# A change to a kernel

A Trainium2 kernel in Tile. Each change is traced through the code before it is run; then its result is given, and at the end why.

## The inputs

From the reference program:

~~~python
D_MODEL = 1024
BATCH = 1
SEQ = 256
DEPTH = 2
HEAD_DIM = 64
A_HEADS = 8
A_KV = 2
B_HEADS = 8
B_KV = 2
C_HEADS = 16
D_FF = 2816
GRID_W = 64
Q_BLOCK = 128
WINDOW = 128
NA_KH = 8
NA_KW = 16
ROPE_THETA = 10000.0
EPS = 1e-6
EVEN_IN = (A_HEADS + 2 * A_KV + B_HEADS + 2 * B_KV) * HEAD_DIM
EVEN_OUT = (A_HEADS + B_HEADS) * HEAD_DIM
ODD_IN = 3 * C_HEADS * HEAD_DIM
ODD_OUT = C_HEADS * HEAD_DIM
NEG_INF = -1e30
DEPTH_2 = 1
N_ATTN_HEADS = 8
ATTN_HEAD_DIM = 64
ATTN_WIDTH = N_ATTN_HEADS * ATTN_HEAD_DIM
N_REC_HEADS = 4
REC_HEAD_DIM = 128
REC_WIDTH = N_REC_HEADS * REC_HEAD_DIM
D_MIX = ATTN_WIDTH + REC_WIDTH
IN_COLS = 3 * ATTN_WIDTH + N_ATTN_HEADS + 4 * REC_WIDTH
CONV_WIDTH = 3
FOX_BLOCK = 128
HGRN_CHUNK = 64
LN_EPS = 1e-5
RMS_EPS = 1e-6
DEEPNORM_ALPHA = (2.0 * DEPTH_2) ** 0.25
DEEPNORM_BETA = (8.0 * DEPTH_2) ** -0.25
_drawn_inputs = setup_inputs
def setup_inputs(seed=0):
    out = dict(first_inputs(seed))
    for name, value in second_inputs(seed + 1).items():
        if name != "x":
            out[name + "_2"] = value
    return out
def setup_inputs(seed=0):
    import zlib
    import numpy as np
    out = dict(_drawn_inputs(seed))
    spreads = {}
    factors = {'a_q_norm': 6.509,
     'a_k_norm': 7.196,
     'b_sink': 8.0,
     'c_rel_bias': 3.087,
     'fox_f_bias_2': 4.666,
     'fox_norm_g_2': 3.433,
     'hgrn_norm_g_2': 6.089,
     'ln_mix_b_2': 2.846,
     'conv_b_2': 8.0,
     'ln_ffn_b_2': 2.737}
    for name, (base, spread) in spreads.items():
        noise = np.random.default_rng([zlib.crc32(name.encode()), seed]).standard_normal(out[name].shape)
        drawn = base * np.exp(spread * noise) if base else spread * noise
        out[name] = __import__('jax').numpy.asarray(drawn.astype(out[name].dtype))
    for name, factor in factors.items():
        out[name] = (out[name] * factor).astype(out[name].dtype)
    return out
~~~

## The kernel

This version passes the check below. Parts that the changes do not touch are left out, as marked.

~~~python
import math
from contextlib import ExitStack, nullcontext
import numpy as np
import concourse.bass as bass
import concourse.tile as tile
from concourse import mybir
from concourse.masks import make_identity
F32 = mybir.dt.float32
F32R = mybir.dt.float32r
AF = mybir.ActivationFunctionType
ALU = mybir.AluOpType
AX = mybir.AxisListType
P = 128
T = 256
D = 1024
DFF = 2816
KD = D // P
KF = DFF // P
BLK = 1024
NSLOT = 23
LOOK = 6
NWB = 5
NRAW = 5
NC1 = 14
NC2 = 7
NDEF = 6
MF = 0
FB = 0
EP = 1
R1 = 1
R2 = 1
P0 = 5
P1 = 16
PM = 2
S1 = 5
B1 = 8
S2 = 5
B2 = 8
COLS = ["ffn1_norm0", "mix_norm0", "ffn2_norm0", "ffn1_norm1", "mix_norm1", "ffn2_norm1",
        "final_norm", "ln_emb_g", "ln_emb_b", "fox_g", "hgrn_g", "ln_mix_g", "ln_mix_b",
        "conv0", "conv1", "conv2", "convb"]
COLW = [8] * 9 + [4, 4, 8, 8] + [44] * 4
COLO = {n: int(sum(COLW[:i])) for i, n in enumerate(COLS)}
NCOL = int(sum(COLW))
def _cols(w, starts, width=P):
    return [w[:, s:s + width] for s in starts]
def _wt(w, c0):
    return w[:, c0:c0 + P].reshape(KD, P, P).transpose(1, 0, 2).reshape(1, P, BLK)
def _ws(w):
    n = w.shape[1]
    assert n == 512
    k = w.shape[0] // P
    return w.reshape(k // 2, 2, P, n).transpose(0, 2, 1, 3).reshape(k // 2, P, BLK)
def _wd(w):
    k, m = w.shape[0] // P, w.shape[1] // P
    t = w.reshape(k, P, m, P).transpose(2, 0, 1, 3).reshape(m * k // 8, 8, P, P)
    return t.transpose(0, 2, 1, 3).reshape(m * k // 8, P, BLK)
def _wo(w):
    h = w.shape[0] // 2
    return np.concatenate([_wd(w[:h]), _wd(w[h:])])
def _ffn_blocks(wg, wu, wd):
    out = []
    for i in range(KF):
        out += [_wt(wg, i * P), _wt(wu, i * P)]
    out.append(_wd(wd))
    return np.concatenate(out)
def stage_blocks(stage, a):
    if stage in ("ffn10", "ffn20", "ffn11", "ffn21"):
        n, l = stage[:4], int(stage[4])
        return _ffn_blocks(a[f"{n}_w_gate"][l], a[f"{n}_w_up"][l], a[f"{n}_w_down"][l])
    if stage == "mix0":
        w, wo = a["even_w_in"][0], a["even_w_out"][0]
        hs = [w[:, i * 64:(i + 1) * 64] for i in range(24)]
        qa, ka, va, qb, kb, vb = hs[:8], hs[8:10], hs[10:12], hs[12:20], hs[20:22], hs[22:24]
        cat = lambda l: np.concatenate(l, axis=1)
        wor = wo.reshape(2, 8, 64, D)[:, HORD].reshape(D, D)
        return np.concatenate([_ws(cat(ka + va + kb + vb)), _ws(cat([qa[i] for i in HORD])),
                               _ws(cat([qb[i] for i in HORD])), _wo(wor)])
    if stage == "mix1":
        w = a["odd_w_qkv"][0]
        out = [_ws(w[:, 2 * D:2 * D + 512]), _ws(w[:, 2 * D + 512:])]
        for t in range(KD):
            out += [_wt(w, t * P), _wt(w, D + t * P)]
        return np.concatenate(out + [_wo(a["odd_w_out"][0])])
    if stage == "mix2":
        w = a["w_in_2"][0]
        qa, ka, va, qr = 0, 512, 1024, 1544
        fr, ir, gr = 2056, 2568, 3080
        out = [_wt(w, qr + t * P) for t in range(4)]
        out += [_wt(w, ka + t * P) for t in range(2)]
        out += [_ws(w[:, fr:fr + 512]), _ws(w[:, ir:ir + 512])]
        out += [_wt(w, ka + t * P) for t in range(2, 4)]
        out += [_wt(w, qa + t * P) for t in range(4)]
        out += [_ws(w[:, va:va + 512]), _ws(w[:, gr:gr + 512])]
        wo = a["w_o_2"][0]
        return np.concatenate(out + [_wo(wo)])
    if stage == "ffn2":
        w, wd = a["w_up_2"][0], a["w_down_2"][0]
        out = []
        for i in range(KF):
            out += [_wt(w, i * P), _wt(w, DFF + i * P)]
        t = np.concatenate([wd[:, c:c + 256].reshape(KF, P, 256) for c in (512, 768)])
        t = t.reshape(KF // 2, 4, P, 256).transpose(0, 2, 1, 3).reshape(KF // 2, P, BLK)
        return np.concatenate(out + [_ws(wd[:, :512]), t])
    raise KeyError(stage)
HORD = [0, 4, 1, 5, 2, 6, 3, 7]
STAGE_NBLK = {"ffn10": 66, "ffn20": 66, "ffn11": 66, "ffn21": 66, "mix0": 20, "mix1": 32, "mix2": 36, "ffn2": 66}
def _rope_tables():
    f = np.float32
    def cs(pos, dim):
        inv = (f(10000.0) ** (-np.arange(0, dim, 2, dtype=f) / f(dim))).astype(f)
        ang = (pos.astype(f)[:, None] * inv[None, :]).astype(f)
        return np.cos(ang).astype(f), np.sin(ang).astype(f)
    pos = np.arange(T)
    cr, sr = cs(pos // 64, 32)
    cc, sc = cs(pos % 64, 32)
    c1, s1 = cs(pos, 64)
    ca = np.concatenate([cr, cr, cc, cc], 1)
    sa = np.concatenate([-sr, sr, -sc, sc], 1)
    cb = np.concatenate([c1, c1], 1)
    sb = np.concatenate([-s1, s1], 1)
    t = np.stack([ca, sa, cb, sb], 1).reshape(2, P, 4 * 64)
    return np.ascontiguousarray(t.transpose(1, 0, 2)).reshape(P, 512)
def _band_mask():
    q, k = np.arange(T)[:, None], np.arange(T)[None, :]
    m = np.where(np.abs(q - k) <= 128, 0.0, -1e30).astype(np.float32)
    return np.ascontiguousarray(m.reshape(2, P, T).transpose(1, 0, 2)).reshape(P, 512)
def mix0_inputs(a):
    sw = np.concatenate([np.arange(16, 32), np.arange(16), np.arange(48, 64), np.arange(32, 48)])
    g = [a["a_q_norm"][0], a["a_q_norm"][0][sw], a["a_k_norm"][0], a["a_k_norm"][0][sw]]
    g = np.concatenate(g + [a["b_sink"][0][HORD]])
    return {"m0tab": np.concatenate([_rope_tables(), _band_mask()], 1),
            "m0row": np.ascontiguousarray(np.broadcast_to(g, (P, g.size)))}
def col_inputs(a):
    c = lambda v: v.reshape(-1, P).T
    return np.ascontiguousarray(np.concatenate([
        c(a["ffn1_norm"][0]), c(a["mix_norm"][0]), c(a["ffn2_norm"][0]),
        c(a["ffn1_norm"][1]), c(a["mix_norm"][1]), c(a["ffn2_norm"][1]),
        c(a["final_norm"]), c(a["ln_emb_g_2"]), c(a["ln_emb_b_2"]),
        c(a["fox_norm_g_2"][0]), c(a["hgrn_norm_g_2"][0]),
        c(a["ln_mix_g_2"][0]), c(a["ln_mix_b_2"][0]),
        c(a["conv_w_2"][0, 0]), c(a["conv_w_2"][0, 1]), c(a["conv_w_2"][0, 2]),
        c(a["conv_b_2"][0])], axis=1))
def mix1_inputs(a):
    c, w = np.arange(64)[:, None], np.arange(64)[None, :]
    cs = np.clip(c - 8, 0, 48)
    m = np.where((w >= cs) & (w < cs + 16), 0.0, -1e30).astype(np.float32)
    mask = np.tile(m, (2, 4))
    q, k = np.arange(T)[:, None], np.arange(T)[None, :]
    ri = k // 64 - q // 64 + 7
    ci = np.clip(k % 64 - q % 64 + 15, 0, 30)
    b = a["c_rel_bias"][0][:, ri, ci].reshape(KD, 2, 2, P, T)
    return {"m1mask": mask, "m1bias": np.ascontiguousarray(b.transpose(0, 3, 1, 2, 4)).reshape(KD, P, BLK)}
LEVELS = [64, 32, 16, 8, 4, 2, 1]
# ... lines 155 to 170 left out
def ffn2_inputs(a):
    return {"f2g": np.ascontiguousarray(a["ln_ffn_g_2"].reshape(1, D)),
            "f2b": np.ascontiguousarray(a["ln_ffn_b_2"].reshape(1, D))}
def host_arrays(a, stages):
    w = np.concatenate([stage_blocks(s, a) for s in stages])
    x = a["x"].reshape(T, KD, P).transpose(2, 1, 0)
    return {"wst": w, "xT": np.ascontiguousarray(x), "cols": col_inputs(a), **mix0_inputs(a), **mix1_inputs(a),
            **mix2_inputs(a), **ffn2_inputs(a)}
class K:
    def __init__(self, tc, ctx, aps, stages):
        self.tc, self.nc, self.aps, self.ctx = tc, tc.nc, aps, ctx
        pool = lambda n, b, **k: ctx.enter_context(tc.tile_pool(name=n, bufs=b, **k))
# ... lines 183 to 193 left out
    def slot(self, name, dt=F32, shape=(P, BLK)):
        t = self.sp.tile([P, BLK], dt, tag="slot", name=name, bufs=NSLOT)
        return t
    def tmp(self, tag, n, bufs=2, dt=F32):
        if n == T:
            return self.tp.tile([P, T], dt, tag="c1", name=tag, bufs=NC1)
        if n == 2 * T:
            return self.tp.tile([P, 2 * T], dt, tag="c2", name=tag, bufs=NC2)
        return self.tp.tile([P, n], dt, tag=tag, name=tag, bufs=bufs)
    def mm_ps(self):
        return self.pp.tile([P, 512], F32, tag="mm", name="mm", bufs=4)
    def six_ps(self):
        self.n6 = (self.n6 + 1) % 6
        return self.sc_ps() if self.n6 >= 4 else self.mm_ps()
    def sc_ps(self):
        return self.pp.tile([P, 512], F32, tag="sc", name="sc", bufs=2)
    def aux_ps(self):
        return self.pp.tile([P, 512], F32, tag="tr", name="aux", bufs=2)
    def load_unit(self, parts=1):
        if self.next_unit >= self.nblk:
            return
        u = self.next_unit
        self.next_unit += 1
        r = self.wp.tile([P, BLK], F32, tag="raw", name="raw", bufs=NRAW)
        n = BLK // parts
        for c in range(0, BLK, n):
            self.nc.sync.dma_start(out=r[:, c:c + n], in_=self.aps["wst"][u][:, c:c + n])
        self.raw[u] = r
    def load_late(self, out, src):
        with self.tc.issue_after(self.first_norm.ins):
            self.nc.gpsimd.dma_start(out=out, in_=src)
    def on_pool(self, b):
        n = b - (self.nblk - STAGE_NBLK["ffn2"])
        return P0 <= n < P1 and n % PM == 0
    def prep(self, parts=1):
# ... lines 229 to 233 left out
        wh = self.wp.tile([P, BLK], F32R, tag="wh", name="wh", bufs=NWB)
        wl = self.wp.tile([P, BLK], F32R, tag="wl", name="wl", bufs=NWB)
# ... lines 236 to 243 left out
    def block(self):
        b = self.cur
        self.cur += 1
        while self.next_prep < min(self.nblk, b + LOOK):
            self.prep()
        return self.ready.pop(b)
    def mm3(self, ps, wh, wl, xh, xl, first, last):
        mm = self.nc.tensor.matmul
        mm(ps, wh, xh, start=first, stop=False)
        mm(ps, wh, xl, start=False, stop=False)
        mm(ps, wl, xh, start=False, stop=last)
    def proj_t(self, ps):
        wh, wl = self.block()
        for k in range(KD):
            s = slice(k * P, (k + 1) * P)
            self.mm3(ps, wh[:, s], wl[:, s], self.xh(k), self.xl(k), k == 0, k == KD - 1)
    def proj_n(self, ps, after=None):
# ... lines 261 to 272 left out
    def mm3n(self, ps, xh, xl, wh, wl, first, last):
        mm = self.nc.tensor.matmul
        mm(ps, xh, wh, start=first, stop=False)
        mm(ps, xh, wl, start=False, stop=False)
        mm(ps, xl, wh, start=False, stop=last)
    def xh(self, k):
        return self.xht[k // 4][:, (k % 4) * T:(k % 4 + 1) * T]
    def xl(self, k):
        return self.xlt[k // 4][:, (k % 4) * T:(k % 4 + 1) * T]
    def x(self, k):
        return self.xt[:, k * T:(k + 1) * T]
    def col(self, n, j):
        o = COLO[n] + j
        return self.cols[:, o:o + 1]
    def setup(self):
        nc = self.nc
        self.xt = self.cp.tile([P, KD * T], F32, name="xt")
        self.cols = self.cp.tile([P, NCOL], F32, name="cols")
# ... lines 291 to 300 left out
        for _ in range(NRAW - 1):
            self.load_unit()
        self.ident = self.cp.tile([P, P], F32, name="ident")
        make_identity(nc, self.ident)
        nident = self.cp.tile([P, P], F32, name="nident")
        nc.vector.tensor_scalar(out=nident, in0=self.ident, scalar1=-1.0, scalar2=None, op0=ALU.mult)
        self.eye = {1.0: self.ident, -1.0: nident}
        self.ones = self.cp.tile([P, P], F32, name="ones")
        nc.vector.memset(self.ones, 1.0)
        self.eps = self.cp.tile([P, 3], F32, name="eps")
# ... lines 311 to 313 left out
    def norm_begin(self):
        self.xht = [self.slot(f"xh{i}", F32R) for i in range(2)]
        self.xlt = [self.slot(f"xl{i}", F32R) for i in range(2)]
# ... lines 317 to 330 left out
    def stat_cols(self, maps):
        ps = self.aux_ps()
        n = len(maps)
        for tt in range(2):
            for i, a in enumerate(maps):
                self.nc.tensor.matmul(ps[:, tt * n + i:tt * n + i + 1], a[:, tt * P:(tt + 1) * P],
                                      self.ones[:, 0:1], start=True, stop=True)
        return ps[:, :2 * n]
    def rsqrt(self, ss, scale, out, eps=0, ln=True):
        nc = self.nc
        n = out.shape[1]
        y, u, t = [self.tmp(f"nw{i}", 16, 3)[:, :n] for i in range(3)]
        nc.scalar.activation(u, ss, AF.Identity, scale=scale, bias=self.eps[:, eps:eps + 1])
        nc.scalar.activation(y, u, AF.Ln)
        self.last_exp = nc.scalar.activation(y, y, AF.Exp, scale=-0.5)
        nc.gpsimd.tensor_tensor(out=t, in0=y, in1=y, op=ALU.mult)
        nc.gpsimd.tensor_tensor(out=t, in0=t, in1=u, op=ALU.mult)
        nc.gpsimd.tensor_scalar(out=t, in0=t, scalar1=-0.5, scalar2=1.5, op0=ALU.mult, op1=ALU.add)
        nc.gpsimd.tensor_tensor(out=out, in0=t, in1=y, op=ALU.mult)
        return out
    def bcast_in(self, cols, sign=(1.0,)):
        dg = self.tmp("dg", len(cols) * T)
        for i, c in enumerate(cols):
            for tt in range(2):
                o = i * T + tt * P
                self.nc.scalar.activation(dg[:, o:o + P], self.eye[sign[i]], AF.Copy, scale=c[:, tt:tt + 1])
        return dg
    def bcast_out(self, dg, name):
        n = dg.shape[1]
        ps = self.aux_ps()
        self.nc.tensor.matmul(ps[:, :n], self.ones, dg, start=True, stop=True)
        out = self.tmp(name, n)
        self.nc.scalar.activation(out, ps[:, :n], AF.Copy)
        return out
    def bcast(self, cols, name):
        return self.bcast_out(self.bcast_in(cols), name)
    def norm_end(self, bcast=True):
        ss = self.stat_cols([self.acc])
        self.rcol = self.rsqrt(ss, 1.0 / D, self.tmp("rc", 2, 2))
        if bcast:
            self.rb = self.bcast([self.rcol], "rb")
    def ln_exp_tables(self):
        with self.tc.issue_after(self.last_act.ins):
            self.nc.scalar.preload_act_table_set("natural_log_exp_and_others")
    def ffn(self, next_gain):
# ... lines 376 to 398 left out
        for j in range(KD):
# ... lines 400 to 412 left out
            else:
                self.trans_tile(j)
    def head_scores(self, qT, kT, sc):
        ps = self.sc_ps().rearrange("p (a b) -> p a b", a=2)
        for qt in range(2):
            self.nc.tensor.matmul(ps[:, qt], qT[:, qt * P:(qt + 1) * P], kT, start=True, stop=True)
        return ps
    def head_exp(self, src, nm, den):
        nc = self.nc
        p = self.tmp("p", 2 * T).rearrange("p (a b) -> p a b", a=2)
        for qt in range(2):
            nc.scalar.activation(p[:, qt], src[:, qt], AF.Exp, bias=nm[:, qt:qt + 1],
                                 accum_out=den[:, qt:qt + 1])
        return p
    def head_norm(self, p, den):
        nc = self.nc
        rd = self.tmp("rd", 2, 3)
        nc.vector.reciprocal(rd, den)
        for qt in range(2):
            nc.vector.tensor_scalar(out=p[:, qt], in0=p[:, qt], scalar1=rd[:, qt:qt + 1],
                                    scalar2=None, op0=ALU.mult)
    def head_T(self, p):
        nc = self.nc
        ps = self.aux_ps().rearrange("p (a b) -> p a b", a=2)
        for qt in range(2):
            for kt in range(2):
                nc.tensor.transpose(ps[:, kt, qt * P:(qt + 1) * P], p[:, qt, kt * P:(kt + 1) * P], self.ident)
        pT = self.tmp("pT", 2 * T).rearrange("p (a b) -> p a b", a=2)
        nc.scalar.activation(pT, ps, AF.Copy)
        return pT
    def head_pv(self, po, pT, v, half):
        for kt in range(2):
            self.nc.tensor.matmul(po[half * 64:half * 64 + 64, :T], v[kt], pT[:, kt],
                                  start=kt == 0, stop=kt == 1)
    def split_tile(self, dh, dl, src):
        self.nc.scalar.activation(dh, src, AF.Copy)
        self.nc.vector.tensor_tensor(out=dl, in0=src, in1=dh.bitcast(F32), op=ALU.subtract)
# ... lines 450 to 471 left out
    def mix0(self, next_gain):
# ... lines 473 to 475 left out
        row = self.ap_.tile([P, 264], F32, tag="m0row", name="m0row", bufs=1)
# ... lines 477 to 486 left out
        CS = lambda n, tt: gq[:, n, tt]
        sink = row[:, 256:264]
        nsink = self.tmp("nsink", 8, 1)
        nc.vector.tensor_scalar(out=nsink, in0=sink, scalar1=-1.0, scalar2=None, op0=ALU.mult)
        def proj(dst, after=None):
            ps = [self.mm_ps() for _ in range(2)]
            for _ in self.proj_n(ps, after):
                pass
            for tt in range(2):
                nc.scalar.activation(dst[:, tt], ps[tt], AF.Copy, scale=self.rcol[:, tt:tt + 1])
        def rms(src, h, tagn):
            ss = self.tmp("ss" + tagn, 2 * h, 1)
            for tt in range(2):
                sq = self.tmp("w2", 512, 2)[:, :h * 64]
                nc.gpsimd.tensor_tensor(out=sq, in0=src[:, tt], in1=src[:, tt], op=ALU.mult)
                nc.vector.tensor_reduce(out=ss[:, tt * h:(tt + 1) * h],
                                        in_=sq.rearrange("p (h d) -> p h d", d=64), axis=AX.X, op=ALU.add)
            rr = self.rsqrt(ss, 1.0 / 64, self.tmp("rr" + tagn, 2 * h, 1))
            for tt in range(2):
                v = src[:, tt].rearrange("p (h d) -> p h d", d=64)
                nc.vector.tensor_tensor(out=v, in0=v, op=ALU.mult,
                                        in1=rr[:, tt * h:(tt + 1) * h].unsqueeze(2).to_broadcast([P, h, 64]))
        def rot(src, dst, h, n, sub):
            for tt in range(2):
                C, S = gq[:, n, tt, 0], gq[:, n, tt, 1]
# ... lines 512 to 519 left out
                SS = S.rearrange("p (g s d) -> p g s d", g=g, s=2).unsqueeze(1).to_broadcast([P, h, g, 2, sub // 2])
# ... lines 521 to 523 left out
                nc.vector.tensor_tensor(out=dst[:, tt], in0=dst[:, tt], in1=t, op=ALU.add)
        def tr(src, c0, dst, scale):
            ps = self.aux_ps().rearrange("p (a b) -> p a b", a=2)
            for tt in range(2):
                nc.tensor.transpose(ps[:, 0, tt * P:(tt + 1) * P], src[:, tt, c0:c0 + P], self.ident)
            nc.scalar.activation(dst, ps[:, 0], AF.Copy, scale=scale)
# ... lines 530 to 533 left out
        kT = self.slot("kT").rearrange("p (n c) -> p n c", n=4)
        qT = [self.slot(f"qT{i}").rearrange("p (n c) -> p n c", n=4) for i in range(2)]
        proj(kv, lambda: self.norm_end(False))
        ka, kb = kv[:, :, 0:128], kv[:, :, 256:384]
# ... lines 538 to 551 left out
        OH = lambda t: oh[t // 4][:, (t % 4) * T:(t % 4 + 1) * T]
        OL = lambda t: ol[t // 4][:, (t % 4) * T:(t % 4 + 1) * T]
        def soft_a(i, ps):
            nm, den = self.tmp("nm", 2, 3), self.tmp("den", 2, 3)
            nc.vector.tensor_reduce(out=nm, in_=ps, axis=AX.X, op=ALU.max, negate=True)
            p = self.head_exp(ps, nm, den)
            self.head_norm(p, den)
            return p
# ... lines 560 to 575 left out
        def head(b, t, half):
            r = slice(64 * half, 64 * half + 64)
            c = 128 + 256 * b + 64 * half
            return lambda: (qT[b][r, t], kT[r, b], [kv[:, kt, c:c + 64] for kt in range(2)], 4 * b + t, half)
        hs = [head(0, t, half) for t in range(4) for half in range(2)]
        for i, _ in enumerate(self.attention(hs, soft_a, OH, OL)):
# ... lines 582 to 587 left out
        for _ in self.out_half(OH, OL, 1, next_gain):
            pass
    def mix1(self, next_gain):
        nc = self.nc
        mask = self.ap_.tile([P, T], F32, tag="m1m", name="m1m", bufs=1)
        self.load_late(mask, self.aps["m1mask"])
        bias = {}
        def load_bias(t):
            b = self.slot("m1b")
            nc.gpsimd.dma_start(out=b, in_=self.aps["m1bias"][t])
            b3 = b.rearrange("p (n k) -> p n k", n=4)
            nc.gpsimd.tensor_tensor(out=b3, in0=b3, in1=mask.unsqueeze(1).to_broadcast([P, 4, T]), op=ALU.add)
            bias[t] = b3
# ... lines 601 to 612 left out
        OH = lambda t: oh[t // 4][:, (t % 4) * T:(t % 4 + 1) * T]
        OL = lambda t: ol[t // 4][:, (t % 4) * T:(t % 4 + 1) * T]
        qk = {}
        def qkproj():
            for t in range(KD):
                q, k = self.tmp("qT", T, 2), self.tmp("kT", T, 2)
                pq = self.mm_ps()[:, :T]
                yield from self.proj_t_steps(pq)
                nc.vector.scalar_tensor_tensor(out=q, in0=pq, scalar=0.125, in1=self.rb,
                                               op0=ALU.mult, op1=ALU.mult)
                pk = self.mm_ps()[:, :T]
                yield from self.proj_t_steps(pk)
                nc.vector.tensor_tensor(out=k, in0=pk, in1=self.rb, op=ALU.mult)
                qk[t] = (q, k)
# ... lines 627 to 642 left out
        def head(t, half):
            r = slice(64 * half, 64 * half + 64)
            c = (2 * t + half) % 8 * 64
            return lambda: (qk[t][0][r], qk[t][1][r], [v[t // 4][:, kt, c:c + 64] for kt in range(2)], t, half)
        main = qkproj()
        for _ in range(4):
# ... lines 649 to 651 left out
        self.interleave(main, att, stop_main=True)
        self.interleave(self.out_half(OH, OL, 0, None), att)
        self.norm_begin()
        for _ in self.out_half(OH, OL, 1, next_gain):
            pass
    def ln_begin(self):
        self.lacc = None
    def ln_tile(self, z, w):
        nc = self.nc
        if self.lacc is None:
            self.lacc = z, w
            return
        acc = self.tmp("lacc", 2 * T, 2)
        for i, v in enumerate((z, w)):
            nc.gpsimd.tensor_tensor(out=acc[:, i * T:i * T + T], in0=v, in1=self.lacc[i], op=ALU.add)
        self.lacc = acc[:, :T], acc[:, T:]
    def ln_end(self, eps, g, b, ndef, SPOS, BPOS):
# ... lines 669 to 671 left out
        with self.tc.manual_schedule(engines={mybir.EngineType.PE}):
# ... lines 673 to 682 left out
            A = self.rsqrt(q, 1.0, self.tmp("lA", 2, 2), eps)
# ... lines 684 to 700 left out
    def ln_apply(self, g, b, tiles):
        nc = self.nc
        for j in tiles:
            x = self.x(j)
            e = nc.gpsimd if j % 2 else nc.vector
            e.tensor_tensor(out=x, in0=self.mb, in1=x, op=ALU.subtract)
            e.tensor_tensor(out=x, in0=x, in1=self.nAb, op=ALU.mult)
            nc.scalar.activation(x, x, AF.Identity, scale=self.col(g, j), bias=self.col(b, j))
            nc.scalar.activation(self.xh(j), x, AF.Copy)
            nc.vector.tensor_tensor(out=self.xl(j), in0=x, in1=self.xh(j).bitcast(F32), op=ALU.subtract)
# ... lines 711 to 723 left out
    def def_tile(self, j, gain):
        nc = self.nc
        o = (j % 3) * 258
        h, l = self.dh[j // 3][:, o:o + T], self.dl[j // 3][:, o:o + T]
        nc.scalar.activation(h, self.x(j), AF.Copy, scale=gain)
        nc.vector.scalar_tensor_tensor(out=l, in0=self.x(j), scalar=gain, in1=h.bitcast(F32),
                                       op0=ALU.mult, op1=ALU.subtract)
    def def_proj(self, i):
        ps = self.six_ps()
        self.dps[i] = ps
        wh, wl = self.block()
        for k in range(KD):
            s = slice(k * P, (k + 1) * P)
            o = (k % 3) * 258
            self.mm3(ps[:, :258], wh[:, s], wl[:, s], self.dh[k // 3][:, o:o + 258],
                     self.dl[k // 3][:, o:o + 258], k == 0, k == KD - 1)
            if k % 2 == 1:
                yield i if k == KD - 1 else None
    def def_out(self, i):
        nc = self.nc
        ps = self.dps.pop(i)
        wb = self.tmp("wgb", 2, 4)
        nc.vector.tensor_copy(wb, ps[:, 256:258])
        v = self.tmp("dv", T)
        nc.vector.scalar_tensor_tensor(out=v, in0=self.mb, scalar=wb[:, 0:1], in1=ps[:, :T],
                                       op0=ALU.mult, op1=ALU.subtract)
        nc.gpsimd.tensor_tensor(out=v, in0=v, in1=self.nAb, op=ALU.mult)
        return v, wb[:, 1:2]
    def trans_tile(self, j):
        nc = self.nc
        if j == 0:
# ... lines 755 to 758 left out
            nc.vector.tensor_tensor(out=self.g2, in0=g, in1=g, op=ALU.mult)
            nc.vector.tensor_scalar(out=self.g2, in0=self.g2, scalar1=1e-5, scalar2=None, op0=ALU.add)
            nc.vector.tensor_tensor(out=self.gg, in0=g, op=ALU.mult,
                                    in1=self.cols[:, COLO["ln_emb_g"]:COLO["ln_emb_g"] + KD])
# ... lines 763 to 769 left out
    def trans(self):
        return self.ln_end(2, "ln_emb_g", "ln_emb_b", 6, S1, B1)
    def mix2(self, first):
        nc = self.nc
        ALPHA = 2.0 ** 0.25
        fa = self.ap_.tile([P, 64], F32, tag="m2fa", name="m2fa", bufs=1)
        self.load_late(fa, self.aps["m2fa"])
        fb = self.ap_.tile([P, 1], F32, tag="m2fb", name="m2fb", bufs=1)
        self.load_late(fb[:8], self.aps["m2fb"])
        tri = self.ap_.tile([P, P], F32, tag="m2tri", name="m2tri", bufs=1)
        self.load_late(tri, self.aps["m2tri"])
        msk = self.ap_.tile([P, BLK], mybir.dt.uint8, tag="m2msk", name="m2msk", bufs=1)
# ... lines 782 to 786 left out
        for tt in range(2):
            pf = self.slot("patf")
            nc.gpsimd.dma_start(out=pf, in_=self.aps["m2pat"][tt])
            pat.append((pf, self.slot("patr", F32R)))
        qrT = self.slot("qrT").rearrange("p (h t) -> p h t", h=4)
        for t in range(4):
            v, b = first[t]
            self.last_act = nc.scalar.activation(qrT[:, t], v, AF.Silu, bias=b)
        fq, fk = [self.slot(n).rearrange("p (h t) -> p h t", h=4) for n in ("fq", "fk")]
        for t in range(2):
            v, b = first[4 + t]
            nc.scalar.activation(fk[:, t], v, AF.Identity, bias=b)
        self.ln_exp_tables()
        with self.tc.issue_after(self.last_act.ins):
            for pf, pr in pat:
                nc.scalar.activation(pr, pf, AF.Copy)
        pat = [pr for _, pr in pat]
        ps = self.aux_ps()
        for k in range(KD):
            nc.tensor.matmul(ps[:8, :T], fa[:, k * 8:(k + 1) * 8], self.x(k), start=k == 0, stop=k == KD - 1)
        nf, na, ng = [self.tmp(n, T, 1)[:8] for n in ("s", "sg", "hp")]
        nc.vector.tensor_scalar(out=nf, in0=ps[:8, :T], scalar1=fb[:8], scalar2=-1.0, op0=ALU.add, op1=ALU.mult)
        nc.vector.scalar_tensor_tensor(out=na, in0=nf, scalar=-1.0, in1=nf, op0=ALU.mult, op1=ALU.min)
        nc.scalar.activation(na, na, AF.Exp)
        nc.scalar.activation(na, na, AF.Ln, bias=1.0)
        nc.vector.scalar_tensor_tensor(out=ng, in0=nf, scalar=0.0, in1=na, op0=ALU.max, op1=ALU.add)
        ncs = self.tmp("t", T, 2)[:8]
        on8 = self.tmp("on8", T, 1)[:8]
        nc.vector.memset(on8, 1.0)
        nc.vector.tensor_tensor_scan(out=ncs, data0=on8, data1=ng, initial=0.0, op0=ALU.mult, op1=ALU.add)
        scr = self.dp.tile([8, T], F32, name="scr")
        nc.gpsimd.dma_start(out=scr, in_=ncs)
        nat = lambda n, dt=F32: self.slot(n, dt).rearrange("p (t c) -> p t c", t=2)
        pf = [self.mm_ps() for _ in range(2)]
        for _ in self.proj_n(pf):
            pass
        f, lf, kr = nat("f"), nat("lf"), nat("kr")
        for tt in range(2):
# ... lines 825 to 835 left out
        for tt in range(2):
            self.split_tile(lh[:, tt], ll[:, tt], lf[:, tt])
        def projn(dst, fn=AF.Copy):
            ps = [self.mm_ps() for _ in range(2)]
            yield from self.proj_n(ps)
            for tt in range(2):
                nc.scalar.activation(dst[:, tt], ps[tt], fn)
        vr = nat("vr")
        for _ in projn(vr):
            pass
        kT = self.slot("kTr").rearrange("p (h t) -> p h t", h=4)
        for h in range(4):
            ps = self.aux_ps()
            for tt in range(2):
                nc.tensor.transpose(ps[:, tt * P:(tt + 1) * P], kr[:, tt, h * P:(h + 1) * P], self.ident)
            nc.scalar.activation(kT[:, h], ps[:, :T], AF.Copy)
        mixn = [self.slot(f"mix{tt}") for tt in range(2)]
        ssr = self.tmp("ssr", 8, 1)
        va = nat("va")
        sg = nat("sgr")
        def main():
            for dst, t, sc in [(fk, 2, 1.0), (fk, 3, 1.0)] + [(fq, t, 0.125) for t in range(4)]:
                ps = self.mm_ps()[:, :T]
                yield from self.proj_t_steps(ps)
                nc.scalar.activation(dst[:, t], ps, AF.Copy, scale=sc)
            yield from projn(va)
        def hgrn():
            for h in range(4):
                E = [self.slot(f"E{tt}").rearrange("p (l t) -> p l t", l=8) for tt in range(2)]
                for tt in range(2):
                    for hf in range(2):
                        ps = self.mm_ps()
                        c = slice(hf * 512, (hf + 1) * 512)
                        hs = slice(h * P, (h + 1) * P)
                        nc.tensor.matmul(ps, lh[:, tt, hs], pat[tt][:, c], start=True, stop=False)
                        nc.tensor.matmul(ps, ll[:, tt, hs], pat[tt][:, c], start=False, stop=True)
                        nc.scalar.activation(E[tt][:, hf * 4:hf * 4 + 4], ps.rearrange("p (l t) -> p l t", l=4), AF.Exp)
                    yield
                k3 = kT[:, h].rearrange("p (t c) -> p t c", t=2)
                q3 = qrT[:, h].rearrange("p (t c) -> p t c", t=2)
                nc.vector.tensor_tensor(out=E[0][:, 7], in0=E[0][:, 7], in1=k3[:, 0], op=ALU.mult)
                nc.vector.tensor_tensor(out=E[1][:, 7], in0=E[1][:, 7], in1=q3[:, 1], op=ALU.mult)
                for l, B in enumerate(LEVELS):
                    for o, src in ((0, k3), (1, q3)):
                        for tt in range(2):
                            v = E[tt][:, l].rearrange("p (n s b) -> p n s b", s=2, b=B)[:, :, o]
                            s = src[:, tt].rearrange("p (n s b) -> p n s b", s=2, b=B)[:, :, o]
                            e = nc.gpsimd if (l * 4 + o * 2 + tt) % 8 < EP else nc.vector
                            e.tensor_tensor(out=v, in0=v, in1=s, op=ALU.mult)
                yield
                A = self.ap_.tile([P, 3, P], F32, tag="A", name="A", bufs=2)
                nc.gpsimd.memset(A, 0.0)
                for l2 in range(4):
                    ps = self.sc_ps().rearrange("p (a b) -> p a b", a=2)
                    for li in range(2):
                        l = 2 * l2 + li
                        for tt in range(2):
                            a, b = (E[tt][:, l], E[tt][:, l]) if l < 7 else (k3[:, tt], q3[:, tt])
                            nc.tensor.matmul(ps[:, li, tt * P:(tt + 1) * P], a, b, start=True, stop=True)
                        nc.vector.copy_predicated(A[:, 0:2], msk[:, l].unsqueeze(1).to_broadcast([P, 2, P]),
                                                  ps[:, li].rearrange("p (t c) -> p t c", t=2))
                    yield
                ps = self.aux_ps()
                nc.tensor.matmul(ps[:, :P], E[0][:, 7], E[1][:, 7], start=True, stop=True)
                nc.scalar.activation(A[:, 2], ps[:, :P], AF.Copy)
                yield
                ps = self.aux_ps()
                hs = slice(h * P, (h + 1) * P)
                nc.tensor.matmul(ps[:, 0:P], A[:, 0], vr[:, 0, hs], start=True, stop=True)
                nc.tensor.matmul(ps[:, P:2 * P], A[:, 2], vr[:, 0, hs], start=True, stop=False)
                nc.tensor.matmul(ps[:, P:2 * P], A[:, 1], vr[:, 1, hs], start=False, stop=True)
                for tt in range(2):
                    o = mixn[tt][:, 512 + h * P:512 + (h + 1) * P]
                    nc.vector.tensor_copy(o, ps[:, tt * P:(tt + 1) * P])
                    jk = self.tmp("jk", P, 2)
                    nc.scalar.activation(jk, ps[:, tt * P:(tt + 1) * P], AF.Square,
                                         accum_out=ssr[:, tt * 4 + h:tt * 4 + h + 1])
                yield
        def mixT(dst, src, gain):
            ps = self.aux_ps()
            for tt in range(2):
                nc.tensor.transpose(ps[:, tt * P:(tt + 1) * P], mixn[tt][:, src * P:(src + 1) * P], self.ident)
            nc.scalar.activation(OH(dst), ps[:, :T], AF.Copy, scale=gain)
            nc.vector.scalar_tensor_tensor(out=OL(dst), in0=ps[:, :T], scalar=gain, in1=OH(dst).bitcast(F32),
                                           op0=ALU.mult, op1=ALU.subtract)
        def hgrn_end(rr):
            for h in range(4):
                for tt in range(2):
                    o = mixn[tt][:, 512 + h * P:512 + (h + 1) * P]
                    nc.vector.scalar_tensor_tensor(out=o, in0=o, scalar=rr[:, tt * 4 + h:tt * 4 + h + 1],
                                                   in1=sg[:, tt, h * P:(h + 1) * P], op0=ALU.mult, op1=ALU.mult)
            for t in range(4):
                mixT(4 + t, 4 + t, self.col("hgrn_g", t))
        kd = self.slot("kd").rearrange("p (h k) -> p h k", h=8)
        kb = [self.slot(f"kb{g}").rearrange("p (h k) -> p h k", h=4) for g in range(2)]
        def fox_bias():
            for g in range(2):
                h = slice(4 * g, 4 * g + 4)
                nc.gpsimd.dma_start(out=kb[g], in_=scr[h, :].partition_broadcast(P))
                t = tri.unsqueeze(1).to_broadcast([P, 4, P])
                nc.gpsimd.tensor_tensor(out=kd[:, h], in0=kb[g][:, :, :P], in1=t, op=ALU.add)
                nc.gpsimd.tensor_tensor(out=kb[g][:, :, P:], in0=kb[g][:, :, P:], in1=t, op=ALU.add)
        den = self.tmp("fden", 16, 1)
        def fox():
            n = 8
            st = {}
            for i in range(n + 3):
                if i < n:
                    r = slice(64 * (i % 2), 64 * (i % 2) + 64)
                    q, k = fq[r, i // 2], fk[r, i // 2]
                    ps = self.sc_ps().rearrange("p (a b) -> p a b", a=2)
                    nc.tensor.matmul(ps[:, 0, :P], q[:, :P], k[:, :P], start=True, stop=True)
                    nc.tensor.matmul(ps[:, 1], q[:, P:], k, start=True, stop=True)
                    nm = self.tmp("nm", 2, 3)
                    mx = self.tmp("mx", 2, 3)
                    for qt, b in enumerate((kd[:, i], kb[i // 4][:, i % 4])):
                        w = b.shape[1]
                        nc.vector.tensor_tensor_reduce(out=ps[:, qt, :w], in0=ps[:, qt, :w], in1=b,
                                                       scale=1.0, scalar=-3e38, op0=ALU.add, op1=ALU.max,
                                                       accum_out=mx[:, qt:qt + 1])
                    nc.vector.tensor_scalar(out=nm, in0=mx, scalar1=-1.0, scalar2=None, op0=ALU.mult)
                    p = self.tmp("p", 2 * T).rearrange("p (a b) -> p a b", a=2)
                    for qt, w in enumerate((P, T)):
# ... lines 959 to 961 left out
                    st[i] = [p, None]
                yield
                j = i - 2
                if 0 <= j < n:
# ... lines 966 to 973 left out
                if 0 <= j < n:
                    p, pT = st.pop(j)
                    if j % 4 == 0:
                        po = self.mm_ps().rearrange("p (t h d) -> p t h d", t=2, h=4)
                    c = slice(j * 64, (j + 1) * 64)
                    nc.tensor.matmul(po[:, 0, j % 4], pT[:, :P], va[:, 0, c], start=True, stop=True)
                    nc.tensor.matmul(po[:, 1, j % 4], pT[:, P:2 * P], va[:, 0, c], start=True, stop=False)
                    nc.tensor.matmul(po[:, 1, j % 4], pT[:, 2 * P:], va[:, 1, c], start=False, stop=True)
                    if j % 4 == 3:
                        g = j // 4
# ... lines 984 to 987 left out
                        for tt in range(2):
# ... lines 989 to 993 left out
                            nc.gpsimd.tensor_tensor(out=sq, in0=o, in1=o, op=ALU.mult)
                            nc.vector.tensor_reduce(out=ss[:, tt * 4:tt * 4 + 4], axis=AX.X, op=ALU.add,
                                                    in_=sq.rearrange("p (h d) -> p h d", h=4))
                        rr = self.rsqrt(ss, 1.0 / 64, self.tmp("frr", 8, 2))
                        for tt in range(2):
                            o3 = mixn[tt][:, g * 256:g * 256 + 256].rearrange("p (h d) -> p h d", h=4)
                            nc.vector.tensor_tensor(out=o3, in0=o3, op=ALU.mult,
                                                    in1=rr[:, tt * 4:tt * 4 + 4].unsqueeze(2).to_broadcast([P, 4, 64]))
                        for t in range(2):
                            mixT(2 * g + t, 2 * g + t, self.col("fox_g", 2 * g + t))
                yield
        oh = [self.slot(f"oh{i}", F32R) for i in range(2)]
        ol = [self.slot(f"ol{i}", F32R) for i in range(2)]
        OH = lambda t: oh[t // 4][:, (t % 4) * T:(t % 4 + 1) * T]
        OL = lambda t: ol[t // 4][:, (t % 4) * T:(t % 4 + 1) * T]
        side = hgrn()
        PEs = lambda f: self.tc.manual_schedule(engines={mybir.EngineType.PE}) if f else nullcontext()
        with PEs(MF & 1):
            if FB == 0:
                fox_bias()
            self.interleave(main(), side, stop_main=True, ratio=R1)
        if FB == 1:
            fox_bias()
        with PEs(MF & 2):
            self.interleave(fox(), side, ratio=R2)
        for _ in projn(sg):
            pass
        rr = self.rsqrt(ssr, 1.0 / P, self.tmp("rrr", 8, 1))
        with self.tc.issue_after(self.last_exp.ins):
            for tt in range(2):
                self.last_act = nc.scalar.activation(sg[:, tt], sg[:, tt], AF.Silu)
        self.ln_exp_tables()
        hgrn_end(rr)
        for _ in self.out_half(OH, OL, 0, None, ALPHA, six=True):
            pass
        self.ln_begin()
        self.def_begin("ln_mix_g", "ln_mix_b")
        for _ in self.out_half(OH, OL, 1, None, None, True):
            pass
        return self.ln_end(1, "ln_mix_g", "ln_mix_b", NDEF, S2, B2)
    def ffn2(self, first):
        nc = self.nc
        hh = [self.slot(f"hh{i}", F32R) for i in range(6)]
        hl = [self.slot(f"hl{i}", F32R) for i in range(6)]
        h = lambda t, k: t[k // 4][:, (k % 4) * T:(k % 4 + 1) * T]
        x2 = [self.slot(f"x2n{i}") for i in range(2)]
        for i in range(KF):
            y = []
            for u in range(2):
                c = u * KF + i
                t = self.tmp("s" if u == 0 else "sg", T)
                if 2 * i + u < len(first):
                    ps, b = first[2 * i + u]
                    nc.scalar.activation(ps, ps, AF.Identity, bias=b)
                else:
                    ps = self.six_ps()[:, :T]
                    self.proj_t(ps)
                nc.scalar.activation(t, ps, AF.Identity, scale=self.col("conv2", c), bias=self.col("convb", c))
                nc.vector.scalar_tensor_tensor(out=t[:, 1:], in0=ps[:, :T - 1], scalar=self.col("conv1", c),
                                               in1=t[:, 1:], op0=ALU.mult, op1=ALU.add)
                nc.vector.scalar_tensor_tensor(out=t[:, 2:], in0=ps[:, :T - 2], scalar=self.col("conv0", c),
                                               in1=t[:, 2:], op0=ALU.mult, op1=ALU.add)
                y.append(t)
            self.last_act = nc.scalar.activation(y[0], y[0], AF.Gelu)
            hp = self.tmp("hp", T)
# ... lines 1059 to 1074 left out
        for gi, (c0, cw) in enumerate(((0, 512), (512, 256), (768, 256))):
            ps = [self.mm_ps()[:, :cw] for _ in range(2)]
            held = []
            for k in range(KF):
# ... lines 1079 to 1082 left out
                w = wh[:, o:o + cw], wl[:, o:o + cw]
                late = gi == 2 and k >= KF - 16
                if late:
                    held.append((k, w))
                for tt in range(1 if late else 2):
                    self.down(ps[tt], h, hh, hl, k, tt, w)
            for tt in range(2):
# ... lines 1090 to 1092 left out
                x = x2[tt][:, c0:c0 + cw]
                nc.vector.tensor_tensor(out=x, in0=ps[tt], in1=x, op=ALU.add)
                nc.vector.bn_stats(out=st[:, tt, gi], in_=x)
                if gi == 2:
                    self.ffn2_out(tt, x2[tt], st[:, tt], gb)
    def ffn2_out(self, tt, x2, st, gb):
# ... lines 1099 to 1107 left out
        for i, c in enumerate(cs):
            x = x2[:, c]
            if i == 2:
                nc.scalar.activation(x, x, AF.Copy, scale=rr)
                nc.gpsimd.tensor_tensor(out=x, in0=x, in1=gb[1][:, c], op=ALU.add)
            else:
                nc.vector.scalar_tensor_tensor(out=x, in0=x, scalar=rr, in1=gb[1][:, c],
                                               op0=ALU.mult, op1=ALU.add)
            if i % 2:
                c = slice(c.stop - 512, c.stop)
                nc.sync.dma_start(out=self.aps["out"][0, tt * P:(tt + 1) * P, c], in_=x2[:, c])
    def down(self, ps, h, hh, hl, k, tt, w):
        s = slice(tt * P, (tt + 1) * P)
        self.mm3n(ps, h(hh, k)[:, s], h(hl, k)[:, s], *w, k == 0, k == KF - 1)
    def proj_t_steps(self, ps):
        wh, wl = self.block()
        for k in range(KD):
            s = slice(k * P, (k + 1) * P)
            self.mm3(ps, wh[:, s], wl[:, s], self.xh(k), self.xl(k), k == 0, k == KD - 1)
            if k % 4 == 3:
                yield
    def out_half(self, oh, ol, half, gain, alpha=None, ln=False, six=False):
        nc = self.nc
        n = 0
        for j in range(KD):
            ps = (self.six_ps() if six else self.mm_ps())[:, :T]
            for k in range(4):
                if n % 8 == 0:
# ... lines 1136 to 1139 left out
                if k % 2 == 1:
                    yield
            x = self.x(j)
            if alpha is not None:
# ... lines 1144 to 1148 left out
            if ln:
# ... lines 1150 to 1152 left out
                self.def_tile(j, self.col("ln_mix_g", j))
    def interleave(self, main, side, stop_main=False, ratio=1):
        live = [main] + [side] * ratio
        while live:
            for g in list(live):
                if g not in live:
                    continue
                try:
                    next(g)
                except StopIteration:
                    live = [o for o in live if o is not g]
                    if g is main and stop_main:
                        return
# ... lines 1166 to 1180 left out
STAGES = ["ffn10", "mix0", "ffn20", "ffn11", "mix1", "ffn21", "mix2", "ffn2"]
def kernel(**inputs):
# ... lines 1183 to 1188 left out
    for n, v in arrays.items():
        aps[n] = nc.dram_tensor(n, v.shape, mybir.dt.from_np(v.dtype), kind="ExternalInput").ap()
    aps["out"] = nc.dram_tensor("out", (1, T, D), F32, kind="ExternalOutput").ap()
# ... lines 1192 to 1197 left out
~~~

## The check

Each version is built for the chip and then run in the instruction-level simulator with its race detector on. The run must end, and the outputs must be finite and agree with the reference within bounds. A version can fail by a data race, a semaphore race, a deadlock, NaN or inf, wrong values, a read of memory that it has not written, or a refusal by the build. The simulator fills memory that was never written with NaN and refuses most reads of bytes that still belong to an earlier tile. Tile gives a tile its slot at its first write; tiles of one tag take their slots in the order in which the code first writes them, while other ready work may be reordered; a deadlock over slots is found when the kernel is built. The race detector takes semaphore waits and drains, with what follows from them, as order. Queue order serves between TensorE's matmuls and transposes, except in the row-tile case below; on another engine it does not order a compute instruction's write after an earlier compute instruction's read, whatever the distance. It also counts as data races, when nothing orders them, two engines on one PSUM bank and 32-partition quadrant, reads included; two matmuls from different row tiles of one tiling mode into one bank and quadrant; and two Pool instructions in which different Q7 cores both read or both write the same 16 partitions, the cores being counted from each operand's start partition. A wait on an engine's compute instruction covers its earlier compute instructions. Most reads of SBUF or PSUM bytes last written under another tensor's name are refused, padding included.

## Change 1, to the kernel above

~~~diff
--- before.py
+++ after.py
@@ -24,11 +24,16 @@
 NC1 = 14
 NC2 = 7
 NDEF = 6
-MF = 0
-FB = 0
+ORD = ["q0", "va", "q1", "k2", "q2", "k3", "q3", "sg"]
+HSC = 0
+FSC = 0
+WM = 10
+WA = 10
+WB = 10
+WF = 10
+SB = 0
+SF = 4
 EP = 1
-R1 = 1
-R2 = 1
 P0 = 5
 P1 = 16
 PM = 2
@@ -89,9 +94,12 @@
         out = [_wt(w, qr + t * P) for t in range(4)]
         out += [_wt(w, ka + t * P) for t in range(2)]
         out += [_ws(w[:, fr:fr + 512]), _ws(w[:, ir:ir + 512])]
-        out += [_wt(w, ka + t * P) for t in range(2, 4)]
-        out += [_wt(w, qa + t * P) for t in range(4)]
-        out += [_ws(w[:, va:va + 512]), _ws(w[:, gr:gr + 512])]
+        for d in ORD:
+            if len(d) == 2 and d[1].isdigit():
+                out.append(_wt(w, (qa if d[0] == "q" else ka) + int(d[1]) * P))
+            else:
+                c = {"va": va, "sg": gr}[d]
+                out.append(_ws(w[:, c:c + 512]))
         wo = a["w_o_2"][0]
         return np.concatenate(out + [_wo(wo)])
     if stage == "ffn2":
@@ -853,14 +861,28 @@
         ssr = self.tmp("ssr", 8, 1)
         va = nat("va")
         sg = nat("sgr")
+        made = {"k0", "k1"}
         def main():
-            for dst, t, sc in [(fk, 2, 1.0), (fk, 3, 1.0)] + [(fq, t, 0.125) for t in range(4)]:
+            for d in ORD:
+                if d == "va":
+                    yield from projn(va)
+                    made.add(d)
+                    continue
+                if d == "sg":
+                    yield from projn(sg)
+                    continue
+                dst, t, sc = (fq if d[0] == "q" else fk), int(d[1]), (0.125 if d[0] == "q" else 1.0)
                 ps = self.mm_ps()[:, :T]
                 yield from self.proj_t_steps(ps)
                 nc.scalar.activation(dst[:, t], ps, AF.Copy, scale=sc)
-            yield from projn(va)
-        def hgrn():
+                made.add(d)
+        hsc = [self.sc_ps, self.mm_ps, self.six_ps][HSC]
+        fsc = [self.sc_ps, self.mm_ps, self.six_ps][FSC]
+        hE, done = {}, []
+        def hgrn_a():
             for h in range(4):
+                while h > len(done) + 1:
+                    yield
                 E = [self.slot(f"E{tt}").rearrange("p (l t) -> p l t", l=8) for tt in range(2)]
                 for tt in range(2):
                     for hf in range(2):
@@ -882,11 +904,19 @@
                             s = src[:, tt].rearrange("p (n s b) -> p n s b", s=2, b=B)[:, :, o]
                             e = nc.gpsimd if (l * 4 + o * 2 + tt) % 8 < EP else nc.vector
                             e.tensor_tensor(out=v, in0=v, in1=s, op=ALU.mult)
+                hE[h] = E
                 yield
+        def hgrn_b():
+            for h in range(4):
+                while h not in hE:
+                    yield
+                E = hE.pop(h)
+                k3 = kT[:, h].rearrange("p (t c) -> p t c", t=2)
+                q3 = qrT[:, h].rearrange("p (t c) -> p t c", t=2)
                 A = self.ap_.tile([P, 3, P], F32, tag="A", name="A", bufs=2)
                 nc.gpsimd.memset(A, 0.0)
                 for l2 in range(4):
-                    ps = self.sc_ps().rearrange("p (a b) -> p a b", a=2)
+                    ps = hsc().rearrange("p (a b) -> p a b", a=2)
                     for li in range(2):
                         l = 2 * l2 + li
                         for tt in range(2):
@@ -910,6 +940,7 @@
                     jk = self.tmp("jk", P, 2)
                     nc.scalar.activation(jk, ps[:, tt * P:(tt + 1) * P], AF.Square,
                                          accum_out=ssr[:, tt * 4 + h:tt * 4 + h + 1])
+                done.append(h)
                 yield
         def mixT(dst, src, gain):
             ps = self.aux_ps()
@@ -940,10 +971,12 @@
             n = 8
             st = {}
             for i in range(n + 3):
+                while i < n and not {f"q{i // 2}", f"k{i // 2}"} <= made or i == 3 and "va" not in made:
+                    yield
                 if i < n:
                     r = slice(64 * (i % 2), 64 * (i % 2) + 64)
                     q, k = fq[r, i // 2], fk[r, i // 2]
-                    ps = self.sc_ps().rearrange("p (a b) -> p a b", a=2)
+                    ps = fsc().rearrange("p (a b) -> p a b", a=2)
                     nc.tensor.matmul(ps[:, 0, :P], q[:, :P], k[:, :P], start=True, stop=True)
                     nc.tensor.matmul(ps[:, 1], q[:, P:], k, start=True, stop=True)
                     nm = self.tmp("nm", 2, 3)
@@ -1006,18 +1039,23 @@
         ol = [self.slot(f"ol{i}", F32R) for i in range(2)]
         OH = lambda t: oh[t // 4][:, (t % 4) * T:(t % 4 + 1) * T]
         OL = lambda t: ol[t // 4][:, (t % 4) * T:(t % 4 + 1) * T]
-        side = hgrn()
-        PEs = lambda f: self.tc.manual_schedule(engines={mybir.EngineType.PE}) if f else nullcontext()
-        with PEs(MF & 1):
-            if FB == 0:
-                fox_bias()
-            self.interleave(main(), side, stop_main=True, ratio=R1)
-        if FB == 1:
-            fox_bias()
-        with PEs(MF & 2):
-            self.interleave(fox(), side, ratio=R2)
-        for _ in projn(sg):
-            pass
+        fox_bias()
+        gens = [[main(), WM, 0], [hgrn_a(), WA, 0], [hgrn_b(), WB, SB], [fox(), WF, SF]]
+        tick = 0
+        while gens:
+            for g in list(gens):
+                if tick < g[2]:
+                    continue
+                g.append(0) if len(g) == 3 else None
+                g[3] += g[1]
+                while g[3] >= 10:
+                    g[3] -= 10
+                    try:
+                        next(g[0])
+                    except StopIteration:
+                        gens.remove(g)
+                        break
+            tick += 1
         rr = self.rsqrt(ssr, 1.0 / P, self.tmp("rrr", 8, 1))
         with self.tc.issue_after(self.last_exp.ins):
             for tt in range(2):
~~~

### Trace

1. Hunks in order.
 - Constants: MF, FB, R1, R2 go; ORD, HSC, FSC, WM, WA, WB, WF, SB, SF come.
 - `stage_blocks("mix2")`: DRAM weight blocks follow ORD.
 - `main`: consumes ORD, sg projection included, and fills the set `made`.
 - `hgrn` splits into `hgrn_a` (tag slot for E, tag mm) and `hgrn_b` (A, tags sc and tr, `mixn`, `ssr`), linked by `hE` and `done`.
 - `fox`: gates on `made`; its scores come from `fsc()`.
 - Driver: four generators in one tick loop; the separate `projn(sg)` is gone.

2. Weight order. Blocks are consumed by `wh, wl = self.block()` in counter order, so the host order must equal the call order. Both sides walk the same ORD: q0, va, q1, k2, q2, k3, q3, sg. "va" and "sg" have non-digit second characters, so they take `_ws`, 4 blocks each. The count is 4+2+8+6+8+8 = 36, matching `"mix2": 36`. Only `main` calls `block()` inside the tick loop; the two hgrn generators and the printed lines of fox do not. `out_half` follows the loop, as its blocks do. The scales 0.125 for q and 1.0 for k are kept.

3. Names. `made`, `hE`, `done`, `hsc`, `fsc` are bound in `mix2` before any generator runs. HSC = FSC = 0 gives `self.sc_ps` for both, as before. The removed constants had their printed uses in the replaced block only. `hgrn_b` rebinds `k3` and `q3` itself, and l = 7 still uses them.

4. Ticks. Weights are 10, so each live generator takes one step per tick, in the order main, a, b, fox, with fox from tick 4.
 - `hgrn_a`, h=0: ticks 0, 1, 2; `hE[0]` is set at tick 2, and b starts the same tick.
 - `hgrn_b`, h=0: four l2 steps in ticks 2-5, `A[:, 2]` at 6, output and `done` at 7.
 - `hgrn_a`, h=1: ticks 3-5. For h=2, `while h > len(done) + 1` holds at 6 and 7 and opens at 8; it runs 8-10. h=3 opens at 14 and runs 14-16.
 - `hgrn_b`: h=1 in 8-13, h=2 in 14-19, h=3 in 20-25.
 Every waiting loop is fed by a generator that does not wait on its waiter beyond this, so tracing ends.

5. Could fox read q, k or va before they are written? The condition parses as `(i < n and not subset) or (i == 3 and "va" not in made)`. Heads 0 and 1 need q0 and k0; k0 and k1 come from `first` before the loop. `made.add(d)` stands after the activation that writes `dst[:, t]`, and va's after its `projn`. The pv step takes j = i-3, so va is first read at i = 3, which the gate guards. Reads are thus emitted after their writes, and Tile's tracked dependencies carry the order.

6. Slot tag, 23 slots: can the second pair of E overrun it? Live at loop start: xh/xl 4, patr 2, qrT 1, fk 1, lh/ll 2 (their allocation is in lines left out; taken as slots), vr 1, kT 1, kd and kb 3, which is 15.
 - Ticks 0-1: E of head 0, 17. Tick 2: fq, 18. Ticks 3-4: E of head 1, 20.
 - E of head 0 is last read at tick 6 by `E[0][:, 7]`. mixn adds 2 at tick 7. va adds 1 once its projection ends; the yields of `proj_n` are not printed.
 - Tick 9: 15 + fq 1 + va 1 + mixn 2 + E 4 = 23 at most. That is exactly the limit.
 - Head 1's E ends at tick 12. Head 3's E raises the count to 22 at tick 15 (`kb[0]` is last read by fox's head 3, before that), which is also the last read of lh, ll and patr. Then 18 remain.

7. Do sg and oh/ol break that? Fox writes only destinations 0-3, so only `oh[0]` and `ol[0]`; `mixT(4 + t` comes after the loop. With 4 steps per `proj_n`, sg is written about tick 20. Head 6 needs q3, made about tick 16, so `j % 4 == 3` first comes at tick 17 or later. 18+2+1 = 21, falling as head 2's E ends at 18. A slower `proj_n` only moves these later. A much quicker one could put sg near tick 14. Would that lock up? The sg write comes after its projection, the last read of the four xh/xl tiles, so their slots could go first. That closes without needing the hidden count.

8. PSUM tag mm, 4 banks. `projn` holds 2 across yields, `po` holds 1 across j = 0..3, and `hgrn_a` uses 1 within a step because the Exp follows before `yield`. `po` starts after va is made, and `hgrn_a` ends about when sg begins; even all together make 2+1+1 = 4. Tag sc: one tile in `hgrn_b`, finished before its `yield`; fox's score tile is consumed in the printed reduce and the exponent lines left out, not kept in `st`. The printed tr tiles are also consumed within a step. At these peaks the code's own order is a feasible allocation order.

9. Weight pool: `b + LOOK` with 6 against NWB = 5 asks for one more than fits. The late `prep` waits for block b's matmuls. Those need xh/xl and the mm tile at the head of its tag, neither of which needs the waiting prep. No new cycle arises from ORD.

10. A, bufs 2: heads run in turn in `hgrn_b`, so no more than one is open at once in code order. The p tiles of fox live for three iterations, against 7 in c2; the two hgrn generators use no c2 tile. jk, nm and mx are short.

11. Races. E is multiplied by Vector and Pool in `hgrn_a` and read by matmuls in `hgrn_b`, under the same tile handles, so dependencies are tracked. Fox's 64-row matmuls start at partition 0 or 64, that is in different row tiles; the Trainium skill's PSUM page requires separation between row tiles sharing a bank. Each head has its own sc tile, both its score matmuls use one row tile, and bank reuse waits for the previous tile's readers. mixn columns differ: fox below 512, hgrn from 512 on.

12. Tail. `ssr` is complete since `hgrn_b` ends before `rsqrt(ssr...)` is emitted. sg holds the raw projection from `projn(sg)` with Copy, then takes Silu once, as before. The added operands keep their engines; no Pool instruction touches PSUM.

13. Forecast: the riskiest new demand is the second E pair, reaching 23 of 23 slots; `while h > len(done) + 1` bounds it, and `hgrn_b` can free E without further slots. The gates in fox close early reads. What stays uncertain is the unprinted yield counts and allocations. No fault follows from the printed lines, so a pass is expected, with a slot deadlock the leading alternative.

Verdict before the run: it passes the check (chance of passing: 81 in 100).

### Result

The version passed the check.

## Why change 1 passed

A near version read memory that it had not written, or went out of bounds:

~~~text
RuntimeError: Attempt to read data for sbuf tensor E1_12706 (id: 1874) accessed memory that's potentially conflicting with
  - dh2_11427 (line 203, 
~~~

From that version to this one:

~~~diff
--- before.py
+++ after.py
@@ -862,8 +862,10 @@
         va = nat("va")
         sg = nat("sgr")
+        made = {"k0", "k1"}
         def main():
             for d in ORD:
                 if d == "va":
                     yield from projn(va)
+                    made.add(d)
                     continue
                 if d == "sg":
@@ -874,4 +876,5 @@
                 yield from self.proj_t_steps(ps)
                 nc.scalar.activation(dst[:, t], ps, AF.Copy, scale=sc)
+                made.add(d)
         hsc = [self.sc_ps, self.mm_ps, self.six_ps][HSC]
         fsc = [self.sc_ps, self.mm_ps, self.six_ps][FSC]
@@ -881,5 +884,5 @@
                 while h > len(done) + 1:
                     yield
-                hE[h] = E = [self.slot(f"E{tt}").rearrange("p (l t) -> p l t", l=8) for tt in range(2)]
+                E = [self.slot(f"E{tt}").rearrange("p (l t) -> p l t", l=8) for tt in range(2)]
                 for tt in range(2):
                     for hf in range(2):
@@ -902,4 +905,5 @@
                             e = nc.gpsimd if (l * 4 + o * 2 + tt) % 8 < EP else nc.vector
                             e.tensor_tensor(out=v, in0=v, in1=s, op=ALU.mult)
+                hE[h] = E
                 yield
         def hgrn_b():
@@ -968,4 +972,6 @@
             st = {}
             for i in range(n + 3):
+                while i < n and not {f"q{i // 2}", f"k{i // 2}"} <= made or i == 3 and "va" not in made:
+                    yield
                 if i < n:
                     r = slice(64 * (i % 2), 64 * (i % 2) + 64)
~~~

The easiest place to break is the hand-over of E from `hgrn_a` to `hgrn_b`. The driver steps `hgrn_a` before `hgrn_b` in each tick, and only `while h not in hE` holds `hgrn_b` back. In the passing version `hE[h] = E` stands after the Exp activations of both tt and after the level products. Head 0 is therefore published at tick 2, and `hgrn_b` then emits matmuls on finished tiles.

In the near version `hE[h] = E = [...]` stood at the allocation. At tick 0 `hgrn_a` wrote only `E[0]` and yielded; in the same tick `hgrn_b` popped the entry and emitted matmuls on `E[1]`, which is first written at tick 1. The message fits: it refuses a read of E1 over memory conflicting with `dh2`. The reading matmul is likely, as the message names no instruction. The deciding rule is the check's: a tile gets its slot at its first write, and most reads of bytes of an earlier tile are refused. Dependencies recorded while tracing cannot make a read wait for a write emitted later.

The other hunks of the pair gate fox on `made`. The message does not concern them.

On a chip. No chip run of this version is shown, and a pass in the simulator leaves that open.

The trace in hindsight. The forecast was right. Step 4 carries it: recounted, `hE[0]` is set at tick 2 and `hgrn_b` starts in that tick, later heads following at ticks 8, 14 and 20. It states the time without stressing that the Exp writes and products come first, and step 13 ranks slot pressure as the main risk instead, so the real hazard is only partly argued.

The count of 23 of 23 in step 6 recounts as 15+1+1+2+4, but it takes lh/ll as slots. Step 7 rests on an assumed 4 yields in `proj_n`; steps 5, 7 and 10 on the unprinted j = i-3 of the pv stage. The pass settles the deadlock doubt for the build, not those counts.

To carry over. When one generator is split into a producer and a consumer linked by a dictionary, and only the entry holds the consumer back, check that the entry is set after the last write to every tile in it, counting the yields in between and the order in which the driver steps them.
